# A change to a kernel

A Trainium2 kernel in raw Bass. Each change is traced through the code before it is run; then its result is given, and at the end why.

## The inputs

From the reference program:

~~~python
D_MODEL = 1024
BATCH = 1
SEQ = 256
DEPTH = 1
ATT_HEADS = 8
ATT_KV_HEADS = 2
ATT_HEAD_DIM = 64
ATT_GROUP = ATT_HEADS // ATT_KV_HEADS
WINDOW = 128
BLOCK = 128
ML_HEADS = 4
ML_HEAD_DIM = 128
ML_CHUNK = 64
CONV_WIDTH = 4
MEM_LEN = 256
X_HEADS = 4
X_HEAD_DIM = 128
N_GROUPS = 4
EXPERTS_PER_GROUP = 8
N_EXPERTS = N_GROUPS * EXPERTS_PER_GROUP
TOP_K = 2
D_EXPERT = 512
MOE_BLOCK = 128
EPS = 1e-6
ATT_Q = ATT_HEADS * ATT_HEAD_DIM
ATT_KV = ATT_KV_HEADS * ATT_HEAD_DIM
ML_W = ML_HEADS * ML_HEAD_DIM
MIX_WIDTH = ATT_Q + ML_W
IN_SPLITS = [ATT_Q, ATT_KV, ATT_KV, 2 * ML_W, ML_W, ML_W, 2 * ML_HEADS]
IN_COLS = sum(IN_SPLITS)
IN_OFFSETS = [int(v) for v in np.cumsum(IN_SPLITS)[:-1]]
DEPTH_2 = 2
N_MIXERS = 4
D_FF = 2816
REL_BUCKETS = 32
REL_MAX_DIST = 2048
REL_HEADS = 8
A_HEADS = 8
A_HEAD_DIM = D_MODEL // A_HEADS
IDX_HEADS = 8
IDX_DIM = 64
TOPK_MAX = 256
Q_BLOCK = 128
A_IN = 3 * D_MODEL + IDX_HEADS * IDX_DIM + IDX_DIM + IDX_HEADS
B_CHUNK = 128
B_GROUPS = 8
def setup_inputs(seed=0):
    out = dict(first_inputs(seed))
    for name, value in second_inputs(seed + 1).items():
        if name != "x":
            out[name + "_2"] = value
    return out
def setup_inputs(seed=0):
    import zlib
    import numpy as np
    out = dict(_drawn_inputs(seed))
    spreads = {}
    factors = {'norm_cross': 8.0,
     'norm_mem': 4.162,
     'b_router_group': 16.131,
     'b_router_expert': 4.452,
     'b_b_in_2': 4.06,
     'b_ln_g_2': 3.416,
     'b_ln_b_2': 8.0,
     'norm_ffn': 3.106,
     'b_b_sp_2': 3.334}
    for name, (base, spread) in spreads.items():
        noise = np.random.default_rng([zlib.crc32(name.encode()), seed]).standard_normal(out[name].shape)
        drawn = base * np.exp(spread * noise) if base else spread * noise
        out[name] = __import__('jax').numpy.asarray(drawn.astype(out[name].dtype))
    for name, factor in factors.items():
        out[name] = (out[name] * factor).astype(out[name].dtype)
    return out
~~~

## The kernel

This version passes the check below. Parts that the changes do not touch are left out, as marked.

~~~python
import itertools
import numpy as np
import concourse.bass as bass
from concourse import mybir
from contextlib import ExitStack
F32 = mybir.dt.float32
F32R = mybir.dt.float32r
I32 = mybir.dt.int32
ALU = mybir.AluOpType
ACT = mybir.ActivationFunctionType
AX = mybir.AxisListType
NEG = -1.0e30
# ... lines 13 to 16 left out
PART = 2048
CONST_AT = {"ident": (0, 128), "upper": (128, 512), "eye": (640, 512), "causal": (1152, 512),
# ... lines 19 to 22 left out
LATE_AT, LATE_W = 3876, 456
# ... lines 24 to 26 left out
T = range(2)
# ... lines 28 to 60 left out
    def up(self, name):
        assert name not in self.now, name
        self.n += self.step
        self.now[name] = self.n
        return self.sem, self.step
    def at(self, name):
        assert not self.known or name in self.known, name
        return self.sem, self.known.get(name, self.step)
# ... lines 69 to 72 left out
def weight_parts():
    parts, stage = [], {}
# ... lines 75 to 114 left out
    rows, columns = ((0, 0), (512, 0)), ((0, 0), (0, 512))
# ... lines 116 to 150 left out
def split_plan(order, more_at):
    buffer, left, after, extra = {}, {}, {}, {}
# ... lines 153 to 155 left out
    for j in order:
        if j == more_at and todo:
            extra[j] = todo.pop(0)
            buffer[extra[j]], left[extra[j]] = SPLIT, None
        after[j] = None
        if buffer[j] < SPLIT and todo:
            after[j] = todo.pop(0)
            buffer[after[j]], left[after[j]] = buffer[j], j
    return buffer, left, after, extra
PLACES = {"ua": ((5672, 4096),), "ub": ((38472, 4096),), "uc": ((42568, 4096),), "ud": ((46664, 4096),),
# ... lines 166 to 171 stand in the diff
def expert_places(first, n):
    at, oldest = {}, list(OPEN)
    for x in range(n):
        some = OPEN if x < n - 20 else STEADY if x < n - len(LAST) else LAST
        at[first + x] = next(p for p in oldest if p in some)
        oldest.remove(at[first + x])
        oldest.append(at[first + x])
# ... lines 179 to 185 stand in the diff
    def __init__(self, nc, ctx, a, out, counts):
        self.nc, self.a, self.out = nc, a, out
        self.base = -(-nc.sbuf_base // 32) * 32
        self.signals, self.counts = {}, counts
# ... lines 190 to 192 left out
        self.first, self.memory, self.cross, self.moe, self.f0, self.A, self.f1, self.f2, self.B, self.f3, self.end = [
            Stage(make, n) for n in STAGES]
        self.rest = Stage(make, "rest")
        self.w_hi, self.w_lo, self.w_used = make("w_hi"), make("w_lo"), make("w_used")
        self.d = {n: make("d_" + n, 16) for n in LANDINGS}
        self.parts, self.at = weight_parts()
        first, f0 = self.at["moe"], self.at["f0"]
        place, ring = expert_places(first, f0 - first)
        place.update({i: f"w{i % RING}" for i in range(first)})
        place.update({i: ring[(i - f0) % RING] for i in range(f0, len(self.parts))})
        self.lands = place
        self.before_it, last = {}, {}
        for i in range(len(self.parts)):
            self.before_it[i] = last.get(place[i])
            last[place[i]] = i
# ... lines 208 to 213 stand in the diff
        for x in range(SPLIT):
            self.left[f0 + x] = max(i for i in self.expert if place[i] in SPLITS)
        at = self.place
        self.cst = at("cst", 0, KEPT_W)
        self.gcol = at("gcol", 1832, 128)
        self.rows = at("rows", 1960, 128)
# ... lines 220 to 223 left out
        self.XT = (at("XTh", 15912, 8, 256, dtype=F32R), at("XTl", 17960, 8, 256, dtype=F32R))
        self.wh = at("wh", 20008, SPLIT, PART, dtype=F32R)
        self.wl = at("wl", 26152, SPLIT, PART, dtype=F32R)
        self.PS = ctx.enter_context(nc.psum_tensor("PS", [128, 4096], F32))
# ... lines 228 to 230 left out
        self.ident, self.iota, self.ones = [self.const(n) for n in ("ident", "iota", "ones")]
        late = self.cst[:, CONST_AT["eye"][0]:CONST_AT["eye"][0] + LATE_W]
        self.late, self.places, self.before, self.slot = late, late[:, 0:256], late[:, 256:288], late[:, 288:296]
        self.ranks, self.odd = late[:, 296:424], late[:, 424:456]
        self.upper = self.const("upper").rearrange("p (j s) -> p j s", j=2)
# ... lines 236 to 240 left out
        self.rtab, self.mhalf, self.ss, self.rstd = tiny(8), tiny(8), tiny(2), tiny(2)
# ... lines 242 to 273 left out
        self.warm = here("warm", 20512, 128)
# ... lines 275 to 281 left out
        self.hT_ = here("hTs", 1536, 4, 128)
# ... lines 283 to 292 left out
        self.xgT = (here("xgT0", 4096, 8, 128), here("xgT1", 5120, 8, 128))
# ... lines 294 to 307 left out
        self.units = {n: [at(f"{n}{x}", o, w) for x, (o, w) in enumerate(p)] for n, p in PLACES.items()}
        self.hs = here("hs", 0, 4, 256)
        self.hr = here("hr", 1024, 4, 256)
        self.hT = (here("hTh", 2048, 22, 256, dtype=F32R), here("hTl", 7680, 22, 256, dtype=F32R))
        self.xg_ = here("xg_", 18864, 2, 1024)
        self.gain = self.xtmp.rearrange("p a b -> p (a b)")
# ... lines 314 to 319 left out
        self.w0, self.w1 = here("w0", 11136, 256), here("w1", 11392, 256)
# ... lines 321 to 327 left out
        self.bv, self.gated = here("bv", 12288, 3072), [here(f"gated{x}", 12288 + 1024 * x, 4, 256) for x in T]
        self.wst, self.wsp, self.zb = here("wst", 15360, 8, 128), here("wsp", 16384, 8, 128), here("zb", 17408, 2, 512)
        self.wsum, self.rbb, self.bcol = here("wsum", 16384, 8, 128), here("rbb", 18432, 256), here("bcol", 18688, 72)
        self.bsp, self.shift = here("bsp", 18864, 8, 128), [here(f"shift{x}", 19888 + 512 * x, 4, 128) for x in T]
        self.diagb = here("diagb", 17408, 2, 128)
        self.junke = here("junke", 0, 2, 1024)
    def place(self, name, o, *dims, dtype=F32):
# ... lines 335 to 337 left out
    def here(self, name, o, *dims, dtype=F32):
        return self.place(name, A0 + o, *dims, dtype=dtype)
    def const(self, name):
        o, n = CONST_AT[name]
        return self.cst[:, o:o + n]
    def tiny(self, n):
        o, self.tiny_at = self.tiny_at, self.tiny_at + n
        assert self.tiny_at <= 512
# ... lines 346 to 367 stand in the diff
        return self.a["wt"][self.part_at[i]:self.part_at[i + 1]].rearrange("(p n) -> p n", p=128)
    def pieces(self, i):
        n, b = self.parts[i][0] * self.parts[i][1], self.buffer[i]
        both = (self.wh[:, b, :], self.wl[:, b, :]) if b < SPLIT else self.more_a
        return [x[:, 0:n] for x in both]
    def weights(self, i):
# ... lines 374 to 398 stand in the diff
        return
    if k.left[i] is not None:
        s.wait_ge(*k.w_used.at(k.left[i]))
    s.wait_ge(*k.landing(i).at(i))
    s.activation(k.pieces(i)[0], k.raw(i), ACT.Copy).then_inc(*k.w_hi.up(i))
def split_lo(v, k, i):
    if i is None:
        return
    v.wait_ge(*k.w_hi.at(i))
    h, l = k.pieces(i)
    v.tensor_tensor(l, k.raw(i), h.bitcast(F32), ALU.subtract).then_inc(*k.w_lo.up(i))
HALVES = (slice(0, 1024), slice(1024, 2048))
def split_half_hi(s, k, i, x):
    s.wait_ge(*(k.landing(i).at(i) if x else k.d[f"half{i}"].at(i)))
    s.activation(k.pieces(i)[0][:, HALVES[x]], k.raw(i)[:, HALVES[x]], ACT.Copy).then_inc(
        *k.w_hi.up(i if x else f"half{i}"))
def split_half_lo(v, k, i, x):
    h, l = [y[:, HALVES[x]] for y in k.pieces(i)]
    v.wait_ge(*k.w_hi.at(i if x else f"half{i}"))
    v.tensor_tensor(l, k.raw(i)[:, HALVES[x]], h.bitcast(F32), ALU.subtract).then_inc(
# ... lines 419 to 423 left out
def rows_of(pe, o, xt, kx, t, w, kw, c0, c1, first, final):
    return three(pe, o, [x[:, kx, 128 * t:128 * t + 128] for x in xt], [x[:, kw, c0:c1] for x in w], first, final)
# ... lines 426 to 428 left out
def add_rows(v, k, m, name, t, nn, b, scale=None):
# ... lines 430 to 436 left out
def enter_half(pe, k, m, t, nn, h, xg=None):
# ... lines 438 to 441 left out
        mm = pe.transpose(k.bank(entry_bank(h, t, nn), 128, 128 * j), src[:, t, o:o + 128], k.ident)
    mm.then_inc(*m.pe.up(f"xt{t}.{nn}"))
def enter_tensor(pe, k, m, t, h, xg=None):
    for nn in T:
        enter_half(pe, k, m, t, nn, h, xg)
def enter_gain(v, k, m, t, nn, ready, landed=None, gain=None, xg=None, x=None):
# ... lines 448 to 453 left out
def enter_high(s, k, m, t, h, xt=None, halves=T):
    for nn in halves:
        s.wait_ge(*m.pe.at(f"xt{t}.{nn}"))
        s.activation((k.XT if xt is None else xt)[0][:, 4 * nn:4 * nn + 4, 128 * t:128 * t + 128],
                     k.bank(entry_bank(h, t, nn)).rearrange("p (k i) -> p k i", k=4), ACT.Copy).then_inc(
            *m.s.up(f"xh{t}.{nn}"))
def enter_scalar(s, k, m, t, h, ready, xg=None):
# ... lines 461 to 466 left out
        mm = pe.transpose(k.bank(2 * t + nn, 128, 128 * j), k.X[:, t, o:o + 128], k.ident)
# ... lines 468 to 475 left out
def enter_squares(s, k, m, t, ready, xg=None):
# ... lines 477 to 479 left out
def enter_low(v, k, m, t, h, xt=None, halves=T):
    for nn in halves:
        hi, lo = [x[:, 4 * nn:4 * nn + 4, 128 * t:128 * t + 128] for x in (k.XT if xt is None else xt)]
        v.wait_ge(*m.s.at(f"xh{t}.{nn}"))
        v.tensor_tensor(lo, k.bank(entry_bank(h, t, nn)).rearrange("p (k i) -> p k i", k=4), hi.bitcast(F32),
                        ALU.subtract).then_inc(*m.v.up(f"xl{t}.{nn}"))
# ... lines 486 to 488 left out
def enter_mean(v, k, m, t, ss=None, rstd=None):
    ss, rstd = (k.ss, k.rstd) if ss is None else (ss, rstd)
# ... lines 491 to 493 left out
def enter_gpsimd(g, k, m, rstd=None):
    rstd = k.rstd if rstd is None else rstd
# ... lines 496 to 502 left out
def first_rows(pe, k, m, i, h):
    def rows(t, k0, k1):
        for kk in range(k0, k1):
            mm = rows_of(pe, k.bank(4 - h + t), k.XT, kk, t, k.weights(i + kk // 4), kk % 4, 0, 512, kk == 0, kk == 7)
        return mm
# ... lines 508 to 519 left out
def deep_tail(pe, k, m, i, xt, nk, h, nxt):
    p0 = nk // 2 - 3
    for t in T:
        for p in range(p0, p0 + 3):
# ... lines 524 to 526 left out
            for nn in T:
                for j in range(2):
                    kk = 2 * p + j
# ... lines 530 to 539 left out
        for nn in T:
# ... lines 541 to 572 left out
def rows_part(pe, k, i, xt, p, nparts, jobs):
    pe.wait_ge(*k.w_lo.at(i))
    w = k.weights(i)
    for b, t, c0, c1 in jobs:
        for j in range(4):
            kk = 4 * p + j
# ... lines 579 to 584 left out
def columns_part(pe, k, m, i, p, xt, banks, name, past, some=range(4)):
    pe.wait_ge(*k.w_lo.at(i))
    w = k.weights(i)
    for c in some:
        if p == 0:
            pe.wait_ge(*past[c])
        for j in range(4):
            kk = 4 * p + j
# ... lines 593 to 604 left out
def warm(pe, k, left, right, b, n):
    for _ in range(n):
        pe.matmul(k.bank(b, 128), lhsT=left, rhs=right, start=True, stop=True)
def first_tensor(pe, k):
    m, PS, bank, XT, MT, M = k.first, k.PS, k.bank, k.XT, k.MT, k.memory
# ... lines 610 to 616 left out
        for kk in range(k0, k1):
# ... lines 618 to 641 left out
        mm = pe.matmul(bank(3, 128, 128 * t), lhsT=k.ones, rhs=k.diag[:, t, :], start=True, stop=True)
# ... lines 643 to 657 left out
        mm = pe.transpose(bank(3, 8, 256 + 8 * t), k.gT[0:8, 128 * t:128 * t + 128], k.ident[0:8, 0:8])
# ... lines 659 to 667 left out
    def turn(t, b, n0):
        for n in range(n0, n0 + 8):
            h, j = (n, 0) if t == 0 else (n // 2, n % 2)
            mm = pe.transpose(PS[:, 512 * b + 128 * (n - n0):512 * b + 128 * (n - n0 + 1)],
                              k.L[t][:, h, 128 * j:128 * j + 128], k.ident)
        mm.then_inc(*m.pe.up(f"pt{t}.{n0}"))
# ... lines 674 to 692 left out
        mm = pe.matmul(bank(7, 128, 128 * t), lhsT=k.ones, rhs=k.diagm[:, t, :], start=True, stop=True)
# ... lines 694 to 713 left out
        mm = pe.matmul(PS[0:4, 3584:3840], lhsT=nlf[:, j, :], rhs=k.upper[:, j, :], start=False, stop=j == 1)
    mm.then_inc(*m.pe.up("crow"))
    rows = [(2, 0, 0, 512), (3, 1, 0, 512)]
# ... lines 717 to 722 left out
        mm = pe.matmul(PS[:, 2048 + 256 * h:2304 + 256 * h], lhsT=k.sel[:, 128 * h:128 * h + 128], rhs=k.crow,
                       start=True, stop=True)
# ... lines 725 to 737 left out
        mm = pe.matmul(PS[:, 256 * h:256 * h + 256], lhsT=k.cv[:, h, 128:256], rhs=k.cv[:, 4 + h, :], start=True,
                       stop=True)
# ... lines 740 to 863 left out
        for nn in T:
# ... lines 865 to 877 left out
    for nn in T:
# ... lines 879 to 881 left out
    m, PS, bank, XT, M, c = k.first, k.PS, k.bank, k.XT, k.memory, k.cross
# ... lines 883 to 886 left out
        for nn in T:
# ... lines 888 to 911 left out
        for nn in T:
# ... lines 913 to 1097 left out
    enter_low(v, k, c, 1, CROSS_BANKS, halves=(0,))
    split_lo(v, k, k.after[i + 3])
    enter_low(v, k, c, 1, CROSS_BANKS, halves=(1,))
# ... lines 1101 to 1118 left out
    def low(t):
        h, l = [x[:, 0:4, 128 * t:128 * t + 128] for x in XT]
        v.wait_ge(*c.s.at(f"oh{t}"))
        v.tensor_tensor(l, bank(t).rearrange("p (h s) -> p h s", h=4), h.bitcast(F32), ALU.subtract).then_inc(
            *c.v.up(f"ol{t}"))
# ... lines 1124 to 1149 left out
        for nn in T:
# ... lines 1151 to 1153 left out
def first_scalar(s, k):
    m, PS, bank, a, XT, M, c = k.first, k.PS, k.bank, k.a, k.XT, k.memory, k.cross
# ... lines 1156 to 1285 left out
    def high(t):
        s.wait_ge(*c.pe.at(f"o{t}"))
        s.activation(XT[0][:, 0:4, 128 * t:128 * t + 128], bank(t).rearrange("p (h s) -> p h s", h=4),
                     ACT.Copy).then_inc(*c.s.up(f"oh{t}"))
# ... lines 1290 to 1294 left out
    for nn in T:
# ... lines 1296 to 1333 left out
def first_sync(sp, k):
# ... lines 1335 to 1343 left out
    ones = CONST_AT["iota"][0]
# ... lines 1345 to 1352 left out
def moe_tensor(pe, k):
    m, bank = k.moe, k.bank
# ... lines 1355 to 1371 left out
    for t, nn in ((1, 0), (1, 1), (0, 1), (0, 0)):
# ... lines 1373 to 1377 left out
    pe.wait_ge(*m.s.at("upper"))
    pe.wait_ge(*m.v.at("both"))
    for t, j in ((0, 0), (1, 0), (1, 1)):
        mm = pe.matmul(bank(0, 32, 32 * t), lhsT=k.upper_r[:, j, 128 * t:128 * t + 128], rhs=k.both[:, j, :],
                       start=False, stop=(t, j) == (1, 1))
    mm.then_inc(*m.pe.up("ranks"))
    for j in range(2):
        mm = pe.matmul(bank(1, 32), lhsT=k.upper_r[:, 0, 128:256], rhs=k.both[:, j, :], start=j == 0, stop=j == 1)
# ... lines 1386 to 1404 left out
        mm = pe.matmul(k.bank(2, 16), lhsT=k.Rk[:, q, :], rhs=k.odp[:, q, :], start=q == 0, stop=q == 3)
# ... lines 1406 to 1409 left out
        mm = pe.matmul(k.bank(3, 32), lhsT=k.Rk[:, q, :].bitcast(F32), rhs=k.odg[:, q, :], start=q == 0, stop=q == 3)
# ... lines 1411 to 1415 left out
        mm = pe.matmul(out, lhsT=k.rest_Rk[:, q, :], rhs=od[:, q], start=q == 0, stop=q == 3)
    mm.then_inc(*m.pe.up(p + "slots"))
def experts_tensor(pe, k):
    m, bank = k.moe, k.bank
    def turn_h(j):
        pe.wait_ge(*m.v.at(f"pr{j}"))
# ... lines 1422 to 1449 stand in the diff
            for t in T:
                mm = pe.matmul(bank(4 + 2 * t + nn), lhsT=k.PT[j % 2][:, 128 * t:128 * t + 128],
                               rhs=k.y[x][:, 512 * nn:512 * nn + 512], start=False, stop=(j, x) == (15, 1))
                if (j, x) == (15, 1):
                    mm.then_inc(*m.pe.up(f"c{t}.{nn}"))
        if j < 15 and nn:
            mm.then_inc(*m.pe.up(f"c{j}"))
    for j in PAIRS:
# ... lines 1458 to 1460 left out
        wide_part("gate", j, 0, 0)
# ... lines 1462 to 1465 left out
            seats_tensor(pe, k)
        wide_part("gate", j, 1, 0)
        if j:
            pe.wait_ge(*m.s.at(f"hc{j - 1}"))
# ... lines 1470 to 1475 stand in the diff
                combine(j - 1, nn)
        if j < 15:
            if j == 0:
# ... lines 1479 to 1501 stand in the diff
    rows(0, 0, 2)
    pe.wait_ge(*k.w_lo.at(i))
# ... lines 1504 to 1512 stand in the diff
    pe.wait_ge(*f.v.at("xl1.1"))
    rows(1, 4, 8).then_inc(*k.w_used.up(i + 1))
def moe_vector(v, k):
    m, bank = k.moe, k.bank
    st, wk = k.st, k.wk
    v.wait_ge(*k.d["late"].at("late"))
    for t in T:
        v.wait_ge(*m.g.at(f"rs{t}"))
        v.wait_ge(*m.pe.at(("lg0", "lg")[t]))
# ... lines 1522 to 1526 left out
    el, o1, o2 = wk[:, 1, :, :], wk[:, 2, :, :], wk[:, 3, :, :]
    def first_hit(p, ready, vals, n, hit, best, mark=ALU.is_equal):
        io, before = [x[:, 0:n].unsqueeze(1).broadcast_to([128, 2, n]) for x in (k.iota, k.before)]
        v.wait_ge(*m.v.at(ready))
# ... lines 1531 to 1549 left out
    v.scalar_tensor_tensor(el, o1, NEG, el, ALU.mult, ALU.add).then_inc(*m.v.up("el2"))
    first_hit("sec", "el2", el, 32, o2, e1)
    v.wait_ge(*m.v.at("sec"))
    v.tensor_tensor(k.both, o1, o2, ALU.add).then_inc(*m.v.up("both"))
# ... lines 1554 to 1589 left out
def slots_ranks(v, k, m, ready, ranks, out, p=""):
# ... lines 1591 to 1619 left out
def experts_vector(v, k):
    m, bank = k.moe, k.bank
# ... lines 1622 to 1625 left out
    def low(j, nn):
        o = slice(512 * nn, 512 * nn + 512)
        v.wait_ge(*m.s.at(f"yh{j}.{nn}"))
        v.scalar_tensor_tensor(k.y[1][:, o], bank(2 + nn), k.gseat[:, j:j + 1], k.y[0][:, o].bitcast(F32), ALU.mult,
                               ALU.subtract).then_inc(*m.v.up(f"yl{j}.{nn}"))
# ... lines 1631 to 1636 left out
    for j in PAIRS:
# ... lines 1638 to 1650 left out
        if j == 15:
            v.wait_ge(*k.d["gf"].at("gf"))
            v.wait_ge(*k.d["gain"].at("f0"))
            v.tensor_tensor(k.gain, k.gain, k.gfin, ALU.mult).then_inc(*m.v.up("gain"))
    f, (a, b, c) = k.f0, range(k.at["f0"], k.at["f0"] + SPLIT)
    def entered(t, nn):
        o = slice(512 * nn, 512 * nn + 512)
        v.wait_ge(*m.v.at("gain"))
        v.wait_ge(*m.pe.at(f"c{t}.{nn}"))
        v.tensor_tensor(k.xg_[:, t, o], bank(4 + 2 * t + nn), k.gain[:, o], ALU.mult).then_inc(*f.v.up(f"xg{t}.{nn}"))
    def split_low(x):
        h, l = [y[:, HALVES[x]] for y in k.pieces(a)]
        v.wait_ge(*k.w_hi.at(a if x else "f0"))
        v.tensor_tensor(l, k.raw(a)[:, HALVES[x]], h.bitcast(F32), ALU.subtract).then_inc(*k.w_lo.up(a if x else "f0"))
    low(15, 0)
# ... lines 1666 to 1681 stand in the diff
    v.wait_ge(*m.s.at("gx"))
    v.tensor_reduce(g2, k.gx, AX.X, ALU.add).then_inc(*m.v.up("gs"))
    v.wait_ge(*m.v.at("gs"))
# ... lines 1685 to 1694 left out
    m, PS = k.moe, k.PS
# ... lines 1696 to 1705 left out
def experts_scalar(s, k):
    m, bank = k.moe, k.bank
    s.wait_ge(*m.v.at("gseat"))
    def high(j, nn):
        s.wait_ge(*k.w_used.at(k.at["down", j][nn]))
        if j:
            s.wait_ge(*m.pe.at(f"c{j - 1}"))
        s.activation(k.y[0][:, 512 * nn:512 * nn + 512], bank(2 + nn), ACT.Copy,
                     scale=k.gseat[:, j:j + 1]).then_inc(*m.s.up(f"yh{j}.{nn}"))
    def turned(j):
        s.wait_ge(*m.pe.at(f"ht{j}"))
        if j:
            s.wait_ge(*k.w_used.at(k.at["down", j - 1][1]))
        s.activation(k.hT_.rearrange("p k i -> p (k i)"), bank(1), ACT.Copy).then_inc(*m.s.up(f"hc{j}"))
    for j in PAIRS:
# ... lines 1721 to 1725 left out
        s.activation(k.sg, bank(0), ACT.Silu, scale=k.rseat[:, j:j + 1]).then_inc(*m.s.up(f"si{j}"))
        if j:
            high(j - 1, 0)
            high(j - 1, 1)
        if j < 15:
            seats_first(s, k, j + 1)
    f, (a, b, c) = k.f0, range(k.at["f0"], k.at["f0"] + SPLIT)
# ... lines 1733 to 1756 stand in the diff
def experts_gpsimd(g, k):
    m = k.moe
    g.wait_ge(*k.d["toep"].at("toep"))
    load_gain(g, k, k.f0, k.a["norm_g_2"][0, 0], m.pe.at("xt15.1g"))
    g.wait_ge(*k.w_used.at(max(i for i in k.expert if k.lands[i] == "uc")))
# ... lines 1762 to 1764 left out
def rest_tensor(pe, k):
    m, bank = k.rest, k.bank
    xT = k.yr[:, 1, :]
    pe.wait_ge(*k.moe.s.at("xc0.0g"))
    pe.wait_ge(*k.moe.v.at("xc0.1g"))
    for b, e, n in ROUNDS:
# ... lines 1771 to 1781 left out
        for q in T:
            for x in T:
                pe.wait_ge(*k.d["rest_w"].at((n, q, x)))
                for j in range(4):
                    kk = 4 * x + j
# ... lines 1787 to 1803 left out
        for nn in T:
# ... lines 1805 to 1809 left out
    m, bank = k.rest, k.bank
# ... lines 1811 to 1880 left out
def rest_sync(sp, k):
    m = k.rest
    sp.wait_ge(*k.d["xn"].at("xn"))
    sp.wait_ge(*k.moe.pe.at("xt0.1g"))
    for b, e, n in ROUNDS:
        for q, name in enumerate(("gate", "up", "down")):
            for x, i in enumerate(k.at[name, e // 2]):
                if x:
                    sp.wait_ge(*m.pe.at(f"w{n}.{q}.0"))
                elif q:
                    sp.wait_ge(*m.pe.at(f"w{n}.{q - 1}.1"))
                elif n:
                    sp.wait_ge(*m.pe.at(f"w{n - 1}.2.1"))
                of = k.part_in(i).rearrange("p (k x n) -> p k x n", k=4, x=2)[:, :, e % 2, :]
                sp.dma_start(k.W0.rearrange("p (k n) -> p k n", k=4), of).then_inc(*k.d["rest_w"].up((n, q, x)))
    sp.wait_ge(*k.d["rest_yd"].at(63))
    sp.wait_ge(*m.v.at("xy1.1"))
def moe_settled(eng, k):
    eng.wait_ge(*k.moe.v.at("most"))
def moe_end_scalar(s, k):
    m = k.f0
# ... lines 1902 to 1907 stand in the diff
def moe_end_vector(v, k):
    m = k.f0
    for t in T:
# ... lines 1911 to 1922 left out
    v.tensor_tensor(k.rstd, k.ss2, k.r1, ALU.mult).then_inc(*m.v.up("rs"))
def moe_end_gpsimd(g, k):
    m = k.f0
    g.wait_ge(*m.v.at("ms"))
# ... lines 1927 to 1934 stand in the diff
        for t in T:
# ... lines 1936 to 2004 stand in the diff
def deep_step(pe, k, i, xt, p, nk, h):
    pe.wait_ge(*k.w_lo.at(i))
    w = k.weights(i)
    for t in T:
        for nn in range(2):
            for j in range(2):
                kk = 2 * p + j
                mm = rows_of(pe, k.bank(h + 2 * t + nn), xt, kk, t, w, j, 512 * nn, 512 * nn + 512, kk == 0,
# ... lines 2013 to 2015 left out
A_HEADS = ((slice(0, 8),), (slice(0, 4), slice(4, 8)))
def a_columns(pe, k, i, p, name, past, width=128):
    m = k.A
    pe.wait_ge(*k.w_lo.at(i + p))
    w = k.weights(i + p)
    for c in range(4):
        if p == 0 and past is not None:
            pe.wait_ge(*m.v.at(f"{past}.{c}"))
        for j in range(4):
            kk = 4 * p + j
# ... lines 2026 to 2030 left out
def a_tensor(pe, k, nxt):
    m, PS, XT, bank = k.A, k.PS, k.XT, k.bank
# ... lines 2033 to 2037 left out
        mm = pe.matmul(bank(3, 128, 128 * t), lhsT=k.ones, rhs=k.diag[:, t, :], start=True, stop=True)
    mm.then_inc(*m.pe.up("rb"))
    a_columns(pe, k, i + 2, 1, "qi", None)
    pe.wait_ge(*k.w_lo.at(i + 4))
    for kk in range(8):
        mm = cols_of(pe, k, 2, XT, kk, k.weights(i + 4), kk, 0, 72, kk == 0, kk == 7)
    mm.then_inc(*k.w_used.up(i + 4))
    def index(b, t, n0, n1):
        for n in range(n0, n1):
            h = head_at(n)
            lo = 64 * (h % 2)
            mm = pe.matmul(PS[:, 512 * b + A_W[t] * (n - n0):512 * b + A_W[t] * (n - n0 + 1)],
                           lhsT=k.qi[lo:lo + 64, h // 2, 128 * t:128 * t + 128],
                           rhs=(k.ki2 if lo else k.ki)[lo:lo + 64, 0:A_W[t]], start=True, stop=True)
        mm.then_inc(*m.pe.up(f"ix{t}.{n0}"))
# ... lines 2053 to 2057 left out
        mm = pe.transpose(bank(3, 8, 8 * t), k.ki[64:72, 128 * t:128 * t + 128], k.ident[64:72, 64:72])
# ... lines 2059 to 2088 left out
    def turn(t, b, n0):
        for n in range(n0, n0 + 8):
            h, j = (n, 0) if t == 0 else (n // 2, n % 2)
            mm = pe.transpose(PS[:, 512 * b + 128 * (n - n0):512 * b + 128 * (n - n0 + 1)],
                              k.La[t][:, h, 128 * j:128 * j + 128], k.ident)
        mm.then_inc(*m.pe.up(f"pt{t}.{n0}"))
# ... lines 2095 to 2120 left out
    def out(p, t):
        nn = p // 2
# ... lines 2123 to 2125 left out
        for j in range(4):
            kk = 4 * (p % 2) + j
# ... lines 2128 to 2143 left out
def a_vector(v, k, nxt):
    m, PS, XT, bank = k.A, k.PS, k.XT, k.bank
# ... lines 2146 to 2171 left out
    def index(t, n):
        h = 8 * t + head_at(n)
        if n == 0:
            v.wait_ge(*m.s.at(f"re{t}.0"))
            v.wait_ge(*m.v.at("wi"))
            v.tensor_scalar(k.sc[t], rel[t][:, 0, :], k.wi[:, h:h + 1], None, ALU.mult).then_inc(*m.v.up(f"ix{t}.0"))
            return
        if n == 4 and t:
            v.wait_ge(*m.s.at("re1.4"))
        v.wait_ge(*m.v.at(f"ix{t}.{n - 1}"))
        v.scalar_tensor_tensor(k.sc[t], rel[t][:, n, :], k.wi[:, h:h + 1], k.sc[t], ALU.mult, ALU.add).then_inc(
            *m.v.up(f"ix{t}.{n}"))
# ... lines 2184 to 2235 left out
    def logits(t, x):
        p, hs = f"{t}.{x}", A_HEADS[t][x]
# ... lines 2238 to 2246 left out
    def shares(t, x):
        p, hs = f"{t}.{x}", A_HEADS[t][x]
# ... lines 2249 to 2253 left out
    def low(t):
        h, l = [x[:, :, 128 * t:128 * t + 128] for x in XT]
        v.wait_ge(*m.s.at(f"oh{t}"))
        v.tensor_tensor(l, PS[:, 1024 * t:1024 * t + 1024].rearrange("p (h s) -> p h s", h=8), h.bitcast(F32),
                        ALU.subtract).then_inc(*m.v.up(f"ol{t}"))
# ... lines 2259 to 2275 left out
    for nn in T:
# ... lines 2277 to 2292 left out
    m, PS, XT = k.A, k.PS, k.XT
# ... lines 2294 to 2307 left out
    def high(t):
        s.wait_ge(*m.pe.at(f"o{t}"))
        s.activation(XT[0][:, :, 128 * t:128 * t + 128],
                     PS[:, 1024 * t:1024 * t + 1024].rearrange("p (h s) -> p h s", h=8), ACT.Copy).then_inc(
            *m.s.up(f"oh{t}"))
# ... lines 2313 to 2353 left out
B_BANKS = ((4, 5), (6, 7), (2, 3), (0, 1))
MIXED_AFTER = {1: (0, 1), 2: (2,), 3: (3,), 4: (4, 5)}
def b_tensor(pe, k, nxt):
    m, bank, XT = k.B, k.bank, k.XT
# ... lines 2358 to 2368 left out
        mm = pe.matmul(bank(3, 128, 128 * t), lhsT=k.ones, rhs=k.diagb[:, t, :], start=True, stop=True)
    mm.then_inc(*m.pe.up("rb"))
    for n in range(1, 6):
        jobs = [(B_BANKS[n % 4][t], t, 0, 512) for t in T]
# ... lines 2373 to 2415 left out
def b_vector(v, k, nxt):
# ... lines 2417 to 2477 left out
    def product(n):
        u = k.uT[:, 4 * n:4 * n + 4, :]
        v.wait_ge(*m.s.at(f"u{n}.3"))
        v.wait_ge(*m.v.at(f"g{n}.3"))
        v.tensor_tensor(u, u, k.gated[n % 2], ALU.mult).then_inc(*m.v.up(f"y{n}"))
    def low(n):
        h, l = [x[:, 4 * n:4 * n + 4, :] for x in k.yT]
        v.wait_ge(*m.s.at(f"yh{n}"))
        v.tensor_tensor(l, k.uT[:, 4 * n:4 * n + 4, :], h.bitcast(F32), ALU.subtract).then_inc(*m.v.up(f"yl{n}"))
# ... lines 2487 to 2533 left out
def b_scalar(s, k, nxt):
# ... lines 2535 to 2552 left out
    def high(n):
        s.wait_ge(*m.v.at(f"y{n}"))
        s.activation(k.yT[0][:, 4 * n:4 * n + 4, :], k.uT[:, 4 * n:4 * n + 4, :], ACT.Copy).then_inc(*m.s.up(f"yh{n}"))
# ... lines 2556 to 2587 left out
def tensor_program(pe, k):
    first_tensor(pe, k)
    ahead = pe.mark_branch_hint_location()
# ... lines 2591 to 2605 left out
def vector_program(v, k):
    first_vector(v, k)
    ahead = v.mark_branch_hint_location()
# ... lines 2609 to 2629 left out
    v.scalar_tensor_tensor(k.rstd[:, 1:2], k.ss2[:, 1:2], 1.0 / 1024, k.rstd[:, 1:2], ALU.mult, ALU.add).then_inc(
        *m.v.up("ms1"))
    end_rows(v, k, 1, 0, 512, "out1")
def scalar_program(s, k):
# ... lines 2634 to 2647 left out
    s.wait_ge(*k.f3.v.at("x0.1"))
    s.activation(k.junke[:, 0, :], k.X[:, 0, :], ACT.Square, accum_out=k.ss[:, 0:1]).then_inc(*m.s.up("sq0"))
    for nn, total in enumerate((k.ss, k.ss2)):
        o = slice(512 * nn, 512 * nn + 512)
        s.wait_ge(*k.f3.v.at(f"x1.{nn}"))
# ... lines 2653 to 2656 left out
    s.activation(k.xg_[:, 1, 512:1024], k.xg_[:, 1, 512:1024], ACT.Copy, scale=k.rstd[:, 1:2]).then_inc(
        *m.s.up("out1"))
    s.wait_ge(*m.s.at("out1"))
    s.dma_start(k.out[0, 128:256, 512:1024], k.xg_[:, 1, 512:1024]).then_inc(*k.d["out2"].up(0))
def gpsimd_program(g, k):
# ... lines 2662 to 2675 left out
    b_gpsimd(g, k)
    enter_gpsimd(g, k, k.f3)
    load_gain(g, k, k.end, a["final_g_2"], k.f3.v.at("xg1.1"))
# ... lines 2679 to 2691 stand in the diff
        sp.wait_ge(*k.end.v.at(f"out{t}"))
        sp.dma_start(k.out[0, 128 * t:128 * t + 128, 0:c1], k.xg_[:, t, 0:c1]).then_inc(*k.d["out"].up(t))
    sp.wait_ge(*k.d["out"].at(1))
    sp.wait_ge(*k.d["out2"].at(0))
def build(nc, a, out, counts):
    with ExitStack() as ctx:
        k = Kernel(nc, ctx, a, out, counts)
        with nc.Block() as block:
            @block.tensor
            def _(pe):
                tensor_program(pe, k)
            @block.vector
            def _(v):
                vector_program(v, k)
            @block.scalar
            def _(s):
                scalar_program(s, k)
            @block.gpsimd
            def _(g):
                gpsimd_program(g, k)
            @block.sync
            def _(sp):
# ... lines 2714 to 2734 left out
~~~

## The check

Each version is built for the chip and then run in the instruction-level simulator with its race detector on. The run must end, and the outputs must be finite and agree with the reference within bounds. A version can fail by a data race, a semaphore race, a deadlock, NaN or inf, wrong values, a read of memory that it has not written, or a refusal by the build. The simulator fills memory that was never written with NaN and refuses most reads of bytes that still belong to an earlier tile. The race detector takes semaphore waits and drains, with what follows from them, as order. Queue order serves between TensorE's matmuls and transposes, except in the row-tile case below; on another engine it does not order a compute instruction's write after an earlier compute instruction's read, whatever the distance. It also counts as data races, when nothing orders them, two engines on one PSUM bank and 32-partition quadrant, reads included; two matmuls from different row tiles of one tiling mode into one bank and quadrant; and two Pool instructions in which different Q7 cores both read or both write the same 16 partitions, the cores being counted from each operand's start partition. A wait on an engine's compute instruction covers its earlier compute instructions. Most reads of SBUF or PSUM bytes last written under another tensor's name are refused, padding included.

## Change 1, to the kernel above

~~~diff
--- before.py
+++ after.py
@@ -166,6 +166,8 @@
           "ue": ((9768, 4096),), "uf": ((13864, 2048), (50760, 2048)), "ug": ((20008, 4096),), "uh": ((24104, 4096),),
           "ui": ((28200, 4096),), "uj": ((15912, 4096),)}
 OPEN = tuple(PLACES)
+FILL = (("uf", 0), ("uc", 1), ("ua", 0), ("ua", 1), ("ub", 1), ("ub", 0), ("ue", 0), ("ug", 0), ("uh", 1), ("uc", 0),
+        ("ud", 0), ("ud", 1), ("ue", 1), ("uf", 1), ("ug", 1), ("ui", 0), ("uh", 0), ("ui", 1), ("uj", 0), ("uj", 1))
 SPLITS, LAST = ("ug", "uh", "ui"), ("ub", "ud", "uj")
 STEADY = tuple(n for n in OPEN if n not in SPLITS)
 RINGS = {"w0": "ua", "w1": "ua", "w2": "ue", "w3": "ue", "w4": "uf"}
@@ -179,7 +181,7 @@
     return at, sorted(RINGS, key=lambda p: (oldest.index(RINGS[p]), p))
 STAGES = ("first", "memory", "cross", "moe", "f0", "A", "f1", "f2", "B", "f3", "end")
 LANDINGS = ("ident", "cst", "rows", "x0", "x1", "rel", "ones", "mem", "b", "toep", "sel", "gmix", "gmem", "ga", "gl", "gc", "late", "gf", "gn", "gcn", "wr", "xn", "zero", "bt", "ki",
-            "wsp", "bsp", "bcol", "bv", "gain", "out", "out2", "w0", "half0", "half1", "ua", "ub", "uc", "ud", "ue", "uf", "uf2", "ug", "uh", "ui", "uj", "w1", "w2", "w3", "w4",
+            "wsp", "bsp", "bcol", "bv", "gain", "out", "out2", "w0", "half0", "half1", "end0", "end1", "end2", "halff", "ua", "ub", "uc", "ud", "ue", "uf", "ug", "uh", "ui", "uj", "w1", "w2", "w3", "w4",
             "rest_xg", "rest_w", "rest_yd", "rest_yy")
 A0 = 32296
 class Kernel:
@@ -208,6 +210,7 @@
             if place[i] in PLACES:
                 last.update({p: i for p in RINGS if RINGS[p] == place[i]})
         self.expert = range(first, f0)
+        self.halved = [self.at["up", 15][1], *self.at["down", 15]]
         self.part_at = [0] + list(itertools.accumulate(128 * nk * w for nk, w, _ in self.parts))
         split = [i for i in range(len(self.parts)) if i not in self.expert]
         self.buffer, self.left, self.after, self.extra = split_plan(split, self.at["a_out"])
@@ -346,22 +349,20 @@
         return self.small[:, o:o + n]
     def bank(self, b, n=512, o=0):
         return self.PS[:, b * 512 + o:b * 512 + o + n]
+    def gate_bank(self, m, h, c, t):
+        return 4 + 2 * t + c % 2 if m is self.f0 else 4 - h + 2 * (c % 2) + t
     def col(self, name, k=0, n=1):
         o = GAIN[name] + k
         return self.gcol[:, o:o + n]
     def raw(self, i):
         n, p = self.parts[i][0] * self.parts[i][1], self.lands[i]
         return self.ring[:, int(p[1]), 0:n]
-    def pieces_of(self, i):
+    def unit_half(self, i, h):
         own = self.units[self.lands[i]]
-        if len(own) == 1:
-            return [(own[0], self.part_in(i), self.d[self.lands[i]])]
-        return [(own[x], self.part_in(i)[:, PART * x:PART * x + PART], self.d[self.lands[i] + ("", "2")[x]]) for x in T]
+        return own[h] if len(own) == 2 else own[0][:, PART * h:PART * h + PART]
     def expert_rows(self, i, n, x):
-        own, o = self.units[self.lands[i]], 1024 * n + 512 * x
-        if len(own) == 1:
-            return own[0][:, o:o + 512]
-        return own[n // 2][:, o % PART:o % PART + 512]
+        o = 1024 * (n % 2) + 512 * x
+        return self.unit_half(i, n // 2)[:, o:o + 512]
     def landing(self, i):
         return self.d[self.lands[i]]
     def part_in(self, i):
@@ -374,25 +375,44 @@
         return [x.rearrange("p (k n) -> p k n", n=self.parts[i][1]) for x in self.pieces(i)]
 def wide(x, n, m):
     return x.unsqueeze(2).broadcast_to([128, n, m])
-def opened(k, place):
+def opened(k, place, h):
     m, c, co = k.first, k.cross, k.at["co"]
-    return {"ua": (k.w_lo.at(co - 2), k.w_lo.at(co - 1)), "ub": (m.s.at("hq1"), c.pe.at("xt1.1"), c.s.at("sq1")),
-            "uc": (m.pe.at("ht1"), m.v.at("kc3"), c.pe.at("qt1")), "ud": (c.pe.at("pt1"),),
-            "ue": (k.w_lo.at(co), k.w_lo.at(co + 1)), "uf": (k.w_lo.at(co - 3), c.pe.at("o1")),
-            "ug": (k.w_used.at(co),), "uh": (k.w_used.at(co + 1),), "ui": (k.w_used.at(co + 1),),
-            "uj": (k.moe.pe.at("lg"), k.w_used.at(co + 1))}[place]
+    return {"ua": ((k.w_lo.at(co - 2),), (k.w_lo.at(co - 1),)), "ub": ((m.s.at("hq1"),), (c.pe.at("xt1.1"), c.s.at("sq1"))),
+            "uc": ((c.pe.at("qt1"),), (m.pe.at("ht1"), m.v.at("kc3"))), "ud": ((c.pe.at("sc1.1"),), (c.pe.at("pt1"),)),
+            "ue": ((k.w_lo.at(co),), (k.w_lo.at(co + 1),)), "uf": ((k.w_lo.at(co - 3),), (c.pe.at("o1"),)),
+            "ug": ((k.w_used.at(co - 1),), (k.w_used.at(co),)), "uh": ((k.w_used.at(co + 1),), (k.w_used.at(co - 1),)),
+            "ui": ((k.w_used.at(co),), (k.w_used.at(co + 1),)),
+            "uj": ((k.moe.pe.at("lg"),), (k.w_used.at(co + 1),))}[place][h]
+def load_half(sp, k, i, h, signal):
+    sp.dma_start(k.unit_half(i, h), k.part_in(i)[:, PART * h:PART * h + PART]).then_inc(*signal)
+def fill_places(sp, k, some):
+    for place, h in some:
+        i = k.at["moe"] + OPEN.index(place)
+        for ready in opened(k, place, h):
+            sp.wait_ge(*ready)
+        load_half(sp, k, i, h, k.landing(i).up((i, int((place, 1 - h) in FILL[0:FILL.index((place, h))]))))
 def load_part(sp, k, i):
     if i >= len(k.parts):
         return
     j = k.before_it[i]
     if i in k.expert:
-        for ready in (opened(k, k.lands[i]) if j is None else (k.w_used.at(j),)):
-            sp.wait_ge(*ready)
-        for to, of, landing in k.pieces_of(i):
-            sp.dma_start(to, of).then_inc(*landing.up(i))
+        sp.wait_ge(*k.w_used.at(j))
+        if i in k.halved:
+            load_half(sp, k, i, 0, k.d[f"end{k.halved.index(i)}"].up(i))
+            load_half(sp, k, i, 1, k.landing(i).up((i, 1)))
+        elif len(k.units[k.lands[i]]) == 2:
+            for h in T:
+                load_half(sp, k, i, h, k.landing(i).up((i, h)))
+        else:
+            sp.dma_start(k.units[k.lands[i]][0], k.part_in(i)).then_inc(*k.landing(i).up((i, 1)))
         return
     if j is not None:
         sp.wait_ge(*(k.w_used if j in k.expert else k.w_lo).at(j))
+    if i == k.at["f0"]:
+        for x in T:
+            sp.dma_start(k.raw(i)[:, HALVES[x]], k.part_in(i)[:, HALVES[x]]).then_inc(
+                *(k.landing(i).up(i) if x else k.d["halff"].up(i)))
+        return
     sp.dma_start(k.raw(i), k.part_in(i)).then_inc(*k.landing(i).up(i))
 def split_hi(s, k, i):
     if i is None:
@@ -1422,28 +1442,26 @@
         for x in range(4):
             mm = pe.transpose(bank(1, 128, 128 * x), k.hr_[:, 128 * x:128 * x + 128], k.ident)
         mm.then_inc(*m.pe.up(f"ht{j}"))
-    def landed(i):
-        for _, _, landing in k.pieces_of(i):
-            pe.wait_ge(*landing.at(i))
-    def wide_part(kind, j, p, b):
-        i = k.at[kind, j][p]
-        landed(i)
-        for n in range(4):
-            kk = 4 * p + n
+    def some(i, h, b, left, first, final):
+        for n in (2 * h, 2 * h + 1):
             for x in T:
                 o = slice(64 * x, 64 * x + 64)
-                mm = pe.matmul(k.PS[o, 512 * b:512 * b + 512], lhsT=k.xgT[j % 2][:, kk, o],
-                               rhs=k.expert_rows(i, n, x), start=kk == 0, stop=kk == 7)
-        mm.then_inc(*k.w_used.up(i))
+                mm = pe.matmul(k.PS[o, 512 * b:512 * b + 512], lhsT=left[:, n, o], rhs=k.expert_rows(i, n, x),
+                               start=first and n == 0, stop=final and n == 3)
+        return mm
+    def product(i, b, left, first, final):
+        if i in k.halved:
+            pe.wait_ge(*k.d[f"end{k.halved.index(i)}"].at(i))
+            some(i, 0, b, left, first, final)
+            pe.wait_ge(*k.landing(i).at((i, 1)))
+        else:
+            pe.wait_ge(*k.landing(i).at((i, 1)))
+            some(i, 0, b, left, first, final)
+        some(i, 1, b, left, first, final).then_inc(*k.w_used.up(i))
+    def wide_part(kind, j, p, b):
+        product(k.at[kind, j][p], b, k.xgT[j % 2][:, 4 * p:4 * p + 4], p == 0, p == 1)
     def down(j, nn):
-        i = k.at["down", j][nn]
-        landed(i)
-        for n in range(4):
-            for x in T:
-                o = slice(64 * x, 64 * x + 64)
-                mm = pe.matmul(k.PS[o, 512 * (2 + nn):512 * (3 + nn)], lhsT=k.hT_[:, n, o],
-                               rhs=k.expert_rows(i, n, x), start=n == 0, stop=n == 3)
-        mm.then_inc(*k.w_used.up(i))
+        product(k.at["down", j][nn], 2 + nn, k.hT_, True, True)
     def combine(j, nn):
         for x, ready in ((0, m.s.at(f"yh{j}.{nn}")), (1, m.v.at(f"yl{j}.{nn}"))):
             pe.wait_ge(*ready)
@@ -1470,6 +1488,8 @@
             for nn in T:
                 down(j - 1, nn)
         wide_part("up", j, 0, 1)
+        if j == 15:
+            continue
         if j:
             pe.wait_ge(*m.v.at(f"PT{j - 1}"))
             for nn in T:
@@ -1479,23 +1499,30 @@
                 pe.wait_ge(*m.v.at("gseat"))
             tokens_in(pe, k, j + 1)
         wide_part("up", j, 1, 1)
-    f = k.f0
+    f, i = k.f0, k.at["f0"]
+    def rows(t, k0, k1):
+        for kk in range(k0, k1):
+            mm = rows_of(pe, bank(k.gate_bank(f, 0, 0, t)), k.XT, kk, t, k.weights(i + kk // 4), kk % 4, 0, 512, kk == 0,
+                         kk == 7)
+        return mm
+    wide_part("up", 15, 1, 1)
+    pe.wait_ge(*m.v.at("PT14"))
+    combine(14, 0)
     turn_h(15)
+    combine(14, 1)
     pe.wait_ge(*m.s.at("hc15"))
     pe.wait_ge(*m.v.at("PT15"))
     down(15, 0)
-    warm(pe, k, k.ones, k.upper[:, 0, 0:128], 1, 4)
+    d = k.at["down", 15][1]
+    pe.wait_ge(*k.d["end2"].at(d))
+    some(d, 0, 3, k.hT_, True, True)
     combine(15, 0)
-    down(15, 1)
+    pe.wait_ge(*k.landing(d).at((d, 1)))
+    some(d, 1, 3, k.hT_, True, True).then_inc(*k.w_used.up(d))
     enter_half(pe, k, f, 0, 0, 0)
     enter_half(pe, k, f, 1, 0, 0)
     warm(pe, k, k.ones, k.upper[:, 0, 0:128], 1, 3)
     combine(15, 1)
-    i = k.at["f0"]
-    def rows(t, k0, k1):
-        for kk in range(k0, k1):
-            mm = rows_of(pe, bank(4 + t), k.XT, kk, t, k.weights(i + kk // 4), kk % 4, 0, 512, kk == 0, kk == 7)
-        return mm
     pe.wait_ge(*f.v.at("xl0.0"))
     pe.wait_ge(*m.s.at("x0.0"))
     pe.wait_ge(*k.w_lo.at("f0"))
@@ -1504,9 +1531,10 @@
     rows(0, 2, 4)
     enter_half(pe, k, f, 0, 1, 0)
     pe.wait_ge(*f.v.at("xl1.0"))
-    pe.wait_ge(*m.s.at("x0.1"))
-    rows(1, 0, 4).then_inc(*k.w_used.up(i))
+    pe.wait_ge(*m.s.at("x1.0"))
+    rows(1, 0, 2)
     enter_half(pe, k, f, 1, 1, 0)
+    rows(1, 2, 4).then_inc(*k.w_used.up(i))
     pe.wait_ge(*k.w_lo.at(i + 1))
     pe.wait_ge(*f.v.at("xl0.1"))
     rows(0, 4, 8)
@@ -1666,16 +1694,17 @@
     entered(0, 0)
     entered(1, 0)
     split_low(0)
+    low(15, 1)
+    enter_low(v, k, f, 0, 0, halves=(0,))
     split_low(1)
-    low(15, 1)
-    for t in T:
-        enter_low(v, k, f, t, 0, halves=(0,))
     entered(0, 1)
+    enter_low(v, k, f, 1, 0, halves=(0,))
     entered(1, 1)
     split_lo(v, k, b)
     for t in T:
         enter_low(v, k, f, t, 0, halves=(1,))
     split_lo(v, k, c)
+    split_lo(v, k, k.after[a])
 def gates_vector(v, k):
     m = k.moe
     g1, e1, g2 = k.st[:, 0:2], k.st[:, 2:4], k.st[:, 4:6]
@@ -1733,24 +1762,27 @@
     def residual(t, nn):
         s.wait_ge(*f.v.at(f"xg{t}.{nn}"))
         s.activation(k.X[:, t, 512 * nn:512 * nn + 512], bank(4 + 2 * t + nn), ACT.Copy).then_inc(*m.s.up(f"x{t}.{nn}"))
+    def split_high(x):
+        s.wait_ge(*(k.landing(a) if x else k.d["halff"]).at(a))
+        s.activation(k.pieces(a)[0][:, HALVES[x]], k.raw(a)[:, HALVES[x]], ACT.Copy).then_inc(
+            *k.w_hi.up(a if x else "f0"))
     turned(15)
     high(15, 0)
+    s.wait_ge(*k.w_used.at(k.left[a]))
+    split_high(0)
     residual(0, 0)
+    high(15, 1)
+    enter_high(s, k, f, 0, 0, halves=(0,))
+    split_high(1)
     residual(1, 0)
-    s.wait_ge(*k.w_used.at(k.left[a]))
-    s.wait_ge(*k.landing(a).at(a))
-    for x in T:
-        s.activation(k.pieces(a)[0][:, HALVES[x]], k.raw(a)[:, HALVES[x]], ACT.Copy).then_inc(
-            *k.w_hi.up(a if x else "f0"))
-    high(15, 1)
-    for t in T:
-        enter_high(s, k, f, t, 0, halves=(0,))
+    enter_high(s, k, f, 1, 0, halves=(0,))
     split_hi(s, k, b)
     residual(0, 1)
+    enter_high(s, k, f, 0, 0, halves=(1,))
+    split_hi(s, k, c)
+    enter_high(s, k, f, 1, 0, halves=(1,))
     residual(1, 1)
-    for t in T:
-        enter_high(s, k, f, t, 0, halves=(1,))
-    split_hi(s, k, c)
+    split_hi(s, k, k.after[a])
 def moe_gpsimd(g, k):
     m = k.moe
     enter_gpsimd(g, k, m)
@@ -1902,6 +1934,7 @@
     for t in T:
         s.wait_ge(*k.moe.s.at(f"x{t}.1"))
         s.activation(k.xg_[:, t, :], k.X[:, t, :], ACT.Square, accum_out=k.ss[:, t:t + 1]).then_inc(*m.s.up(f"sq{t}"))
+    split_hi(s, k, k.after[k.at["f0"] + 1])
     for t in T:
         s.wait_ge(*m.v.at(f"xf{t}"))
         s.activation(k.xg_[:, t, :], k.X[:, t, :], ACT.Square, accum_out=k.ss2[:, t:t + 1]).then_inc(*m.s.up(f"sf{t}"))
@@ -1927,8 +1960,11 @@
     g.tensor_tensor(k.r1, k.r1, k.mhalf[:, 0:2], ALU.pow).then_inc(*m.g.up("r1"))
     g.wait_ge(*m.v.at("mf"))
     g.tensor_tensor(k.ss2, k.ss2, k.mhalf[:, 0:2], ALU.pow).then_inc(*m.g.up("r2"))
+def turn_banks(k, m, h, c):
+    if c < 10:
+        return [h + 2 * (c % 2) + t for t in T]
+    return [k.gate_bank(m, h, 9, t) for t in T]
 def ffn_tensor(pe, k, m, i, h, nxt):
-    g = 4 - h
     if m is not k.f0:
         first_rows(pe, k, m, i, h)
     def turn(c, b):
@@ -1936,69 +1972,77 @@
             slot = 2 * (c % 2) + t
             pe.wait_ge(*m.v.at(f"pr{c}.{t}"))
             for j in range(2):
-                mm = pe.transpose(k.bank(b + t, 128, 128 * j), k.hr[:, slot, 128 * j:128 * j + 128], k.ident)
+                mm = pe.transpose(k.bank(b[t], 128, 128 * j), k.hr[:, slot, 128 * j:128 * j + 128], k.ident)
             mm.then_inc(*m.pe.up(f"ht{c}.{t}"))
     for c in range(1, 11):
-        jobs = [(g + 2 * (c % 2) + t, t, 0, 512) for t in T]
+        jobs = [(k.gate_bank(m, h, c, t), t, 0, 512) for t in T]
         if c >= 2:
             pe.wait_ge(*m.v.at(f"pr{c - 2}.1"))
+        elif m is k.f0:
+            pe.wait_ge(*k.moe.s.at("x0.1"))
+            pe.wait_ge(*k.moe.s.at("x1.1"))
         rows_part(pe, k, i + 2 * c, k.XT, 0, 2, jobs)
-        turn(c - 1, h + 2 * ((c - 1) % 2))
+        late = m is k.f0 and c == 1
+        if not late:
+            turn(c - 1, turn_banks(k, m, h, c - 1))
         rows_part(pe, k, i + 2 * c + 1, k.XT, 1, 2, jobs)
+        if late:
+            turn(c - 1, turn_banks(k, m, h, c - 1))
     pe.wait_ge(*m.v.at("tl9.1"))
     i += 22
     deep_step(pe, k, i, k.hT, 0, 22, h)
-    turn(10, g + 2)
+    turn(10, turn_banks(k, m, h, 10))
     for p in range(1, 8):
         deep_step(pe, k, i + p, k.hT, p, 22, h)
     pe.wait_ge(*m.v.at("tl10.1"))
     deep_tail(pe, k, m, i, k.hT, 22, h, nxt)
 def ffn_vector(v, k, m, i, h, nxt):
-    g = 4 - h
     def turn(c, b):
         for t in T:
             hi, lo = [x[:, 2 * c:2 * c + 2, 128 * t:128 * t + 128] for x in k.hT]
             v.wait_ge(*m.s.at(f"th{c}.{t}"))
-            v.tensor_tensor(lo, k.bank(b + t, 256).rearrange("p (k i) -> p k i", k=2), hi.bitcast(F32),
+            v.tensor_tensor(lo, k.bank(b[t], 256).rearrange("p (k i) -> p k i", k=2), hi.bitcast(F32),
                             ALU.subtract).then_inc(*m.v.up(f"tl{c}.{t}"))
     for c in range(11):
         if c:
-            turn(c - 1, h + 2 * ((c - 1) % 2))
-        split_lo(v, k, k.after[i + 2 * c])
+            turn(c - 1, turn_banks(k, m, h, c - 1))
+        if c or m is not k.f0:
+            split_lo(v, k, k.after[i + 2 * c])
         for t in T:
             slot = 2 * (c % 2) + t
             v.wait_ge(*m.s.at(f"si{c}.{t}"))
-            v.scalar_tensor_tensor(k.hr[:, slot, :], k.bank(g + 2 * (c % 2) + t, 256, 256), k.rstd[:, t:t + 1],
+            v.scalar_tensor_tensor(k.hr[:, slot, :], k.bank(k.gate_bank(m, h, c, t), 256, 256), k.rstd[:, t:t + 1],
                                    k.hs[:, slot, :], ALU.mult, ALU.mult).then_inc(*m.v.up(f"pr{c}.{t}"))
         split_lo(v, k, k.after[i + 2 * c + 1])
     i += 22
-    turn(10, g + 2)
+    turn(10, turn_banks(k, m, h, 10))
     for p in range(8):
         split_lo(v, k, k.after[i + p])
     tail_vector(v, k, m, i + 10, h, nxt, 0.5)
 def ffn_scalar(s, k, m, i, h, nxt, factor):
-    g = 4 - h
     def turn(c, b):
         for t in T:
             s.wait_ge(*m.pe.at(f"ht{c}.{t}"))
             s.activation(k.hT[0][:, 2 * c:2 * c + 2, 128 * t:128 * t + 128],
-                         k.bank(b + t, 256).rearrange("p (k i) -> p k i", k=2), ACT.Copy).then_inc(
+                         k.bank(b[t], 256).rearrange("p (k i) -> p k i", k=2), ACT.Copy).then_inc(
                 *m.s.up(f"th{c}.{t}"))
     for c in range(11):
         if c:
-            turn(c - 1, h + 2 * ((c - 1) % 2))
-        split_hi(s, k, k.after[i + 2 * c])
+            turn(c - 1, turn_banks(k, m, h, c - 1))
+        if c or m is not k.f0:
+            split_hi(s, k, k.after[i + 2 * c])
         if c == 0:
             s.wait_ge(*factor)
         s.wait_ge(*k.w_used.at(i + 2 * c + 1))
         for t in T:
             if c >= 2:
                 s.wait_ge(*m.v.at(f"pr{c - 2}.{t}"))
-            s.activation(k.hs[:, 2 * (c % 2) + t, :], k.bank(g + 2 * (c % 2) + t, 256), ACT.Silu,
+            s.activation(k.hs[:, 2 * (c % 2) + t, :], k.bank(k.gate_bank(m, h, c, t), 256), ACT.Silu,
                          scale=k.rstd[:, t:t + 1]).then_inc(*m.s.up(f"si{c}.{t}"))
-        split_hi(s, k, k.after[i + 2 * c + 1])
+        if c or m is not k.f0:
+            split_hi(s, k, k.after[i + 2 * c + 1])
     i += 22
-    turn(10, g + 2)
+    turn(10, turn_banks(k, m, h, 10))
     for p in range(8):
         split_hi(s, k, k.after[i + p])
     tail_scalar(s, k, m, i + 10, h, nxt)
@@ -2679,13 +2723,12 @@
     enter_gpsimd(g, k, k.end)
 def sync_program(sp, k):
     first_sync(sp, k)
-    ahead = k.at["moe"] + OPEN.index("uj")
-    for i in range(k.at["moe"], ahead):
-        load_part(sp, k, i)
+    fill_places(sp, k, FILL[:-1])
     moe_settled(sp, k)
     with sp.If(sp.value_load(k.most[0:1, :]) > SEATS):
         rest_sync(sp, k)
-    for i in range(ahead, len(k.parts)):
+    fill_places(sp, k, FILL[-1:])
+    for i in range(k.at["moe"] + len(OPEN), len(k.parts)):
         load_part(sp, k, i)
     for t in T:
         c1 = (1024, 512)[t]
~~~

### Trace

1. Hunks in order.
- FILL: lists 20 (place, half) pairs.
- LANDINGS: drops `uf2`, adds `end0..2` and `halff`.
- `halved`: names up15[1] and both down15 parts.
- `gate_bank`, `unit_half`, `expert_rows`: bank and half-unit addressing.
- `opened`, `load_half`, `fill_places`, `load_part`: half-unit DMAs and their waits.
- `experts_tensor`: `some`/`product`, the j = 15 tail reordered, f0 gate rows in banks 4 and 6.
- `experts_vector`, `experts_scalar`: tail reordered, `after[a]` split early.
- `moe_end_scalar`: splits `after[f0+1]`.
- `ffn_*`: `turn_banks`, late turn for c = 1, c = 0 splits skipped for f0.
- `sync_program`: fills, then the branch, then the last half of `uj`.

2. Can the landing counts be met by the wrong DMAs? A filled place gets two 16s on one semaphore, named (i,0) then (i,1); `int((place, 1 - h) in FILL[...])` gives 1 only to the second issued, so uc (half 1 first) still ends with (i,1). PE waits only for (i,1), i.e. 32, the full sum of both DMAs. The Trainium skill's DMA page says an intermediate value tells nothing, while the full count means landed; no intermediate value is used here. The next load of a place follows `w_used.at(j)`, so no third DMA mixes in. A later whole part adds 16 as (i,1); uf adds two again. Halved parts use `end{x}` for half 0 and the landing for half 1, waited separately.

3. Do the ring halves match their waits? Ring slots are 2048 apart: w0 at 5672, w1 7720, w2 9768, w3 11816, w4 13864. The old waits tie ua to co-2, co-1, ue to co, co+1 and uf's first unit to co-3; the halves follow the slots in order. Split buffers: wh0 20008, wh1 22056, wh2 24104, wl0 26152, wl1 28200, wl2 30248. ug = wh0, wh1; uh = wh2, wl0; ui = wl1, wl2. Waits are co-1, co; co+1, co-1; co, co+1, which needs buffers 0, 1, 2 for co-1, co, co+1. `buffer[after[j]] = buffer[j]` rotates by three, and the old ug wait on co alone needs co+1 in buffer 2. The three agree.

4. ub half 1 is filled before half 0 and does not wait for `hq1`. It waits for `c.s.at("sq1")`, a later ScalarE instruction in the cross stage, and a wait covers earlier ones of that engine. Half 0 is issued after those waits plus its own. For uc half 1 without `qt1`, and ud half 0 with `sc1.1` only, the tensors there are in left-out lines; nothing printed decides them.

5. uj is 15912 to 20008: half 0 is XTh, half 1 XTl. Half 0 waits for `lg`; half 1 comes later on the same queue, so it inherits that wait and adds `co+1`. Half 0 is now issued before the overflow branch. Whether `W0` or another branch tensor lies in XTh is not printed. No printed branch line reads XT.

6. Does the PE tail deadlock? At j = 15, `continue` skips combine(14) and up p1; both follow the loop. up15 p1 completes, `PT14` is waited for, combine(14,0) runs, turn_h(15) waits for `pr15`, combine(14,1) follows and raises `c14`. Scalar runs `turned(15)` (needs ht15) before `high(15,0)` (needs c14), so no cycle there. down(15,0) writes bank 2 after combine(14,0) has waited for both its readers. `some(d, 0, 3, ...)` writes bank 3 after combine(14,1) has waited for yh14.1 and yl14.1. The bank 3 group stays open across combine(15,0), which writes banks 4 and 6, so no bits of bank 3 are cleared. The two 64-column halves lie in different quadrants, so each n = 0 start is safe: the PSUM page puts the clear on bank by written quadrants.

7. Scalar and vector against PE at the end. high(15,1) needs only residual(0,0) and split_high(0) before it; those need xg0.0 and `halff`. low(15,1) follows split_low(0), fed by w_hi "f0". combine(15,1) is therefore reached. PE then waits for xl0.0: enter_high(0, half 0) follows high(15,1), and enter_low(0) follows low(15,1). Next, w_lo(i) needs split_high(1)/split_low(1), and xg0.1 needs c0.1, already raised. xl1.0 needs residual(1,0), then enter_high. enter_half(1,1) needs xg1.1, which vector makes before split_lo(b). xl0.1 and xl1.1 need xh0.1 and xh1.1, which follow split_hi(b) and split_hi(c), needing only loads. No cycle.

8. Banks of f0's first gates. Combine writes bank 4+2t+nn; gates c = 0 go to 4 and 6. Vector reads 4 as xg0.0, scalar as x0.0 after it; PE waits for `x0.0` before rows(0) and `x1.0` before rows(1). Gates c = 1 go to 5 and 7, after waits on x0.1 and x1.1. At c = 2, banks 4 and 6 are reused after pr0.1, which follows both si0. Turn banks are 0,1 then 2,3; pr2 comes after tl1 in vector order, so turn(2) into 0,1 is free.

9. Turn 10 for f0 uses gate_bank 9, banks 5 and 7. Gates c = 10 occupy 4 and 6, and the wait on pr10.t covers pr9. deep_step writes 0 to 3. For other stages gate_bank(9) is 4-h+2+t, equal to the old g+2+t.

10. Does XT get overwritten while uj holds weights? enter_high writes XTh after `xt0.0`, and enter_half is issued after the final `some(d, 1, ...)`. On PE, matmuls complete in order, as the TensorE page states, so the last weight reads are over. xg_ (51160 on) overlaps uf's second unit; c0.0 comes after uf's last use.

11. Early splits: after[a] waits for `w_used.at(a)`, raised by rows(1,2,4), which needs xl1.0 and xg1.1, both independent of that split. after[f0+1] waits for w_used(i+1), needing xl1.1, which vector makes before split_lo(c). Scalar skips both at c = 0. Vector skips only the first (already done) and keeps after[i+1] following pr0. PE's c = 1 needs w_lo(i+3), done; its late turn waits for pr0, which depends on rows already issued. PE's c = 2 needs w_lo(i+4), made after pr0. Each split occurs exactly once.

12. Is xg_ overwritten too early by the squares? Scalar passes enter_high(1, (1,)), hence xt1.1, before moe_end_scalar, so all transposes have read it.

13. f0's raw load: half 0 on `halff`, half 1 on its ring landing, waited for in that order; both follow the same `w_used.at(j)`. Its place maps to ua, ue or uf, never to LAST, and no load waits for a part behind it.

14. Weighing: no printed line yields a fault. Riskiest are the half fills of uc, ud and uj, whose occupants are partly unseen. The riskiest visible new access is the gate matmul into bank 6, closed by `pe.wait_ge(*m.s.at("x1.0"))`. The forecast is a pass, with a data race in an early half fill as the main alternative.

Verdict before the run: it passes the check (chance of passing: 80 in 100).

### Result

The version passed the check. It also gave the right result on a Trainium2 chip.

## Why change 1 passed

A near version failed with a semaphore race:

~~~text
SemaphoreRace: PE (I-4511) waits for semaphore $191 s_d_ub >= 16, which can be met by SP (I-17346) (incremented it to 16) and also by SP (I-17348) (incremented it to 32): on hardware the wait may pass after either.
~~~

From that version to this one:

~~~diff
--- before.py
+++ after.py
@@ -391,5 +391,5 @@
         for ready in opened(k, place, h):
             sp.wait_ge(*ready)
-        load_half(sp, k, i, h, k.landing(i).up((i, h)))
+        load_half(sp, k, i, h, k.landing(i).up((i, int((place, 1 - h) in FILL[0:FILL.index((place, h))]))))
 def load_part(sp, k, i):
     if i >= len(k.parts):
~~~

The most fragile place is the completion count of a place filled in two DMAs. The code sets the rule: `up` names each count in issue order, and `product` waits for the name `(i, 1)`. That name must therefore be the second DMA issued. `FILL` issues half 1 before half 0 for ub, uc and uh. The kept line, `int((place, 1 - h) in FILL[0:FILL.index((place, h))])`, gives 1 only to the later DMA, so `(i, 1)` stands at 32 for all ten filled places.

The near version named the count by half, `up((i, h))`. For ub, half 1 came first and took `(i, 1)` at 16, and half 0 took `(i, 0)` at 32. The message shows this: PE waits for `s_d_ub >= 16`, and SP raises it to 16 and then to 32. Of the three reversed places, ub is the first that PE awaits, as the second entry of `OPEN`.

By the DMA page, two DMAs in flight on one semaphore can fill a count of 16 between them, and only the full count means that the data has landed. Even without that mixing, a count of 16 says nothing of half 0. With 32 as the target, both DMAs must have finished. The later load of that place comes behind `w_used.at(j)`.

The trace in hindsight. Step 2 decided it: it names uc as a reversed place and derives 32 as the full sum. ub and uh are reversed too.

Step 7 is false in three phrases.
- high(15,1) "needs only residual(0,0) and split_high(0) before it": `turned(15)` and `high(15,0)` also precede it, and `high` waits for `w_used` of the second down part and for `c14`.
- "xh0.1 and xh1.1, which follow split_hi(b) and split_hi(c)": xh0.1 precedes `split_hi(c)` and also follows `residual(0,1)`.
- "needing only loads": `split_hi` also waits for `w_used.at(k.left[i])`.

The omitted waits on PE are raised by instructions issued earlier there, and `residual(0,1)` waits for `xg0.1`, which VectorE makes once c0.1 is raised, so no cycle arises.

Steps 4 and 5 left the occupants of uc, ud and uj to unseen lines. The pass shows no reported conflict there on the path that ran.

To carry over. When two DMAs share one semaphore and their issue order comes from a table, check that the name the consumer waits for belongs to the second DMA issued, for every reversed entry.
